# A change to a kernel

A Trainium2 kernel in Tile. Each change is traced through the code before it is run; then its result is given, and at the end why.

## The inputs

From the reference program:

~~~python
D_MODEL = 1024
BATCH = 1
SEQ = 1024
DEPTH = 1
GLA_HEADS = 4
GLA_DK = D_MODEL // 2
GLA_DV = D_MODEL
GLA_HK = GLA_DK // GLA_HEADS
GLA_HV = GLA_DV // GLA_HEADS
GLA_RANK = 16
GLA_TAU = 16.0
GLA_CHUNK = 64
SB_HEADS = 8
SB_WIDTH = D_MODEL
SB_HD = SB_WIDTH // SB_HEADS
SB_BLOCK = 128
N_BRANCH = 2
EPS = 1e-6
SPLIT_SIZES = [GLA_DK, GLA_DK, GLA_DV, GLA_DV, GLA_RANK,
               SB_WIDTH, SB_WIDTH, SB_WIDTH, SB_WIDTH, N_BRANCH * D_MODEL]
SPLIT_IDX = [int(v) for v in np.cumsum(SPLIT_SIZES)[:-1]]
IN_COLS = int(sum(SPLIT_SIZES))
kernel_name = "gla_stickbreaking_gated_hybrid"
_drawn_inputs = setup_inputs
def setup_inputs(seed: int = 0) -> dict:
    key = jax.random.key(seed)
    ks = jax.random.split(key, 12)
    f = jnp.float32
    x = jax.random.normal(ks[0], (BATCH, SEQ, D_MODEL), f)
    norm_g = 1.0 + 0.02 * jax.random.normal(ks[1], (D_MODEL,), f)
    w_in = jax.random.normal(ks[2], (D_MODEL, IN_COLS), f) * D_MODEL ** -0.5
    w_dec_up = jax.random.normal(ks[3], (GLA_RANK, GLA_DK), f) * GLA_RANK ** -0.5
    b_dec = 0.1 * jax.random.normal(ks[4], (GLA_DK,), f)
    gla_norm_g = 1.0 + 0.02 * jax.random.normal(ks[5], (GLA_HV,), f)
    w_pa = jax.random.normal(ks[6], (GLA_DV, D_MODEL), f) * GLA_DV ** -0.5
    w_pb = jax.random.normal(ks[7], (SB_WIDTH, D_MODEL), f) * SB_WIDTH ** -0.5
    b_gate = 0.01 * jax.random.normal(ks[8], (N_BRANCH * D_MODEL,), f)
    w_o = jax.random.normal(ks[9], (D_MODEL, D_MODEL), f) * D_MODEL ** -0.5
    final_g = 1.0 + 0.02 * jax.random.normal(ks[10], (D_MODEL,), f)
    return {"x": x, "norm_g": norm_g, "w_in": w_in, "w_dec_up": w_dec_up, "b_dec": b_dec,
            "gla_norm_g": gla_norm_g, "w_pa": w_pa, "w_pb": w_pb, "b_gate": b_gate,
            "w_o": w_o, "final_g": final_g}
def setup_inputs(seed=0):
    import zlib
    import numpy as np
    out = dict(_drawn_inputs(seed))
    spreads = {}
    factors = {'norm_g': 3.724, 'b_dec': 4.247, 'gla_norm_g': 23.771, 'b_gate': 27.805, 'final_g': 8.518}
    for name, (base, spread) in spreads.items():
        noise = np.random.default_rng([zlib.crc32(name.encode()), seed]).standard_normal(out[name].shape)
        drawn = base * np.exp(spread * noise) if base else spread * noise
        out[name] = __import__('jax').numpy.asarray(drawn.astype(out[name].dtype))
    for name, factor in factors.items():
        out[name] = (out[name] * factor).astype(out[name].dtype)
    return out
~~~

## The kernel

This version passes the check below. Parts that the changes do not touch are left out, as marked.

~~~python
import math
from contextlib import ExitStack
import concourse.bass as bass
import concourse.tile as tile
from concourse import mybir
from concourse._compat import with_exitstack
from concourse.masks import make_identity
F32 = mybir.dt.float32
F32R = mybir.dt.float32r
AF = mybir.ActivationFunctionType
ALU = mybir.AluOpType
PSUM = bass.MemoryType.PSUM
P = 128
T = 1024
D = 1024
KB = D // P
NT = T // P
HALF = 512
EPS = 1e-6
GLA_H = 4
SB_H = 8
DV = 256
# ... lines 23 to 25 left out
RANK = 16
C_GQ, C_GK, C_GV, C_GG, C_GR = 0, 512, 1024, 2048, 3072
C_SQ, C_SK, C_SV, C_SG, C_MA, C_MB = 3088, 4112, 5136, 6160, 7184, 8208
SB_PLAN = [0, 0, 0, 1, 0, 0, 1, 0]
BANKS = {"pp": 3, "z": 2}
WARM = (13, 4)
GLA_AT = 63
EDGE = 224
SCRATCH = 1024
class Line:
    def __init__(self, items):
        self.items = list(items)
    def run(self, n=None):
        while self.items and (n is None or n > 0 or not self.items[0][1]):
            f, unit = self.items.pop(0)
            f()
            if unit and n is not None:
                n -= 1
class Pairs:
    def __init__(self, jobs, late):
# ... lines 46 to 55 stand in the diff
            nxt = self.jobs[i + 1] if i + 1 < len(self.jobs) else None
            if u == 0:
                self.jobs[i]["split"][3]()
            elif nxt and u in (2, 4, 6):
                nxt["split"][u // 2 - 1]()
            if u == 1 and i + 2 < len(self.jobs):
                self.jobs[i + 2]["load"]()
            due = self.late.pop(0) if self.late else None
            self.jobs[i]["unit"](u)
            if due:
                due()
            self.at += 1
            if n is not None:
                n -= 1
@with_exitstack
def hybrid_layer(ctx: ExitStack, tc: tile.TileContext, x, norm_g, w_in, w_up, b_dec,
                 gla_g, w_pa, w_pb, b_gate, w_o, final_g, out):
    nc = tc.nc
# ... lines 74 to 76 left out
    edge = ctx.enter_context(tc.tile_pool(name="edge", bufs=1, side="right"))
    edge.tile([P, EDGE // 4], F32, tag="edge", name="edge")
    const = ctx.enter_context(tc.tile_pool(name="const", bufs=1))
    dram = ctx.enter_context(tc.tile_pool(name="dram", bufs=1, space=bass.MemoryType.DRAM))
    ps = ctx.enter_context(tc.tile_pool(name="ps", bufs=2, space=PSUM))
    sw = ctx.enter_context(tc.tile_pool(name="sw", bufs=3, reuse_waits="tile"))
    ev = ctx.enter_context(tc.tile_pool(name="ev", bufs=5, reuse_waits="tile"))
    hp = ctx.enter_context(tc.tile_pool(name="hp", bufs=1, side="right", reuse_waits="tile"))
    def dram_set(nm, count, shape, dt=F32):
        return [dram.tile(shape, dt, tag=f"{nm}{i}", name=f"d_{nm}{i}") for i in range(count)]
    d_q, d_k = (dram_set(nm, SB_H, [P, 2, T]) for nm in "qk")
    d_v = dram_set("v", SB_H, [P, NT, 2, P])
    d_sg = dram_set("sg", SB_H, [P, T])
    d_osb = dram_set("osb", SB_H, [P, T])
    d_gq, d_gk, d_e1, d_e2 = (dram_set(nm, GLA_H, [P, T]) for nm in ("gq", "gk", "e1", "e2"))
    d_gv = dram_set("gv", GLA_H, [P, NT, 2, DV])
    d_gg = dram_set("gg", GLA_H, [P, 2, T])
    d_ogl = dram_set("ogl", 2, [P, 2, GLA_H, T])
    d_ga, d_gb, d_ma = (dram_set(nm, KB, [P, T]) for nm in ("ga", "gb", "ma"))
    d_a21 = dram_set("a21", 2, [P, 4, HALF])
    d_t = dram_set("t", 8, [P, 4, HALF])
    d_s = {nm: dram_set("s" + nm, 2, [P, 2, HALF]) for nm in ("S3", "A22")}
    ident = const.tile([P, P], F32, tag="ident", name="ident")
    make_identity(nc, ident)
    warm = ps.tile([P, HALF], F32, tag="av", name="warm", bufs=1)
    def keep_warm(n):
        for _ in range(n):
# ... lines 104 to 108 left out
    def load_cols(vrow):
# ... lines 110 to 112 left out
        pt = ps.tile([P, HALF], F32, tag="tr", name="vcol_ps")
        nc.tensor.transpose(pt[:, 0:22], vrow, ident[0:22, 0:22])
        nc.vector.tensor_copy(vcol, pt[:, 0:22])
    def split(src, hi, lo, eng=nc.vector):
        nc.scalar.activation(hi, src, AF.Copy)
        eng.tensor_sub(lo, src, hi.bitcast(F32))
    def half(n):
        return slice(n * HALF, (n + 1) * HALF)
    def raw_tile():
        return sw.tile([P, KB, DV], F32, tag="raw", name="raw", bufs=2)
    def w_tile(s):
        return sw.tile([P, KB, P], F32R, tag="w" + s, name="w" + s)
    def load_w(w, c0, eng=nc.vector, raw=None):
        raw = raw_tile()[:, :, 0:P] if raw is None else raw
        nc.sync.dma_start(raw, w[:, c0:c0 + P].rearrange("(k p) c -> p k c", p=P))
        hi, lo = w_tile("h"), w_tile("l")
        split(raw, hi, lo, eng)
        return hi, lo
    def load_w256(w, c0):
        raw = raw_tile()
        nc.sync.dma_start(raw, w[:, c0:c0 + DV].rearrange("(k p) c -> p k c", p=P))
        res = []
        for i in range(2):
            hi, lo = (w_tile(s).rearrange("p k c -> p (k c)").rearrange("p (k c) -> p k c", c=DV) for s in "hl")
            split(raw[:, 4 * i:4 * i + 4], hi, lo)
            res.append((hi, lo))
        return res
    def proj_t(w, quads, n, tag="pp"):
        whi, wlo = w
        pt = ps.tile([P, HALF], F32, tag=tag, name=tag, bufs=BANKS[tag])
# ... lines 143 to 149 left out
    def proj_n(ws, quads, tb, n=DV, early=False):
        pt = ps.tile([P, HALF], F32, tag="pp", name="pp", bufs=3)
        cs = slice(tb % 4 * P, (tb % 4 + 1) * P)
        ops = {}
        for kb in range(KB):
            q = quads[tb // 4, kb % 2]
            h_, l_ = q[0][:, kb // 2, cs], q[1][:, kb // 2, cs]
            whi, wlo = ws(kb)
            ops[kb] = (h_, whi), (h_, wlo), (l_, whi)
        order = ([(kb, i) for half_ in ((0, 2, 1, 3), (4, 6, 5, 7)) for i in (0, 2, 1) for kb in half_] if early else
                 [(kb, i) for kb in range(KB) for i in range(3)])
        for k, (kb, i) in enumerate(order):
            nc.tensor.matmul(pt[:, 0:n], *ops[kb][i], start=k == 0, stop=k == 3 * KB - 1)
        return pt[:, 0:n]
    def rows_of(ws):
        return lambda kb: (ws[kb // 4][0][:, kb % 4], ws[kb // 4][1][:, kb % 4])
    def rstd_of(ssq, inv_n, r):
        nc.vector.tensor_scalar(r, ssq, inv_n, EPS, op0=ALU.mult, op1=ALU.add)
        nc.gpsimd.tensor_tensor(r, r, nhalf, op=ALU.pow)
    def pair_job(w, c0, evict, before=None):
        t = {}
        def load():
            raw = raw_tile()
            nc.sync.dma_start(raw, w[:, c0:c0 + DV].rearrange("(k p) c -> p k c", p=P))
            b = raw.rearrange("p (j two) (e c) -> p two e j c", two=2, c=P)
            tt = sw.tile([P, 4, 4, P], F32, tag="tt", name="tt", bufs=1)
            t2, t1, t3, t4 = (tt[:, i] for i in range(4))
# ... lines 177 to 180 left out
            t["b"], t["tt"] = b, tt
        def two(nm, src):
            hi, lo = (w_tile(s).rearrange("p k c -> p (k c)").rearrange("p (e j c) -> p e j c", e=2, c=P)
                      for s in "hl")
            split(src, hi, lo)
            for e in range(2):
                t[nm[e]] = (hi[:, e], lo[:, e])
        def b22():
            hi, lo = (sw.tile([P, 4, P], F32R, tag="d" + s, name="d" + s, bufs=1) for s in "hl")
            split(t["b"][:, 1, 1], hi, lo)
            t["B22"] = hi, lo
        splits = [lambda: two(("B11", "B21"), t["b"][:, :, 0]), lambda: two(("T2", "T1"), t["tt"][:, 0:2]),
                  b22, lambda: two(("T3", "T4"), t["tt"][:, 2:4])]
        def product(bank, b, a, first=False):
            if first:
                t[bank] = ps.tile([P, HALF], F32, tag="pp", name="pp", bufs=3)
            pt, (bh, bl), (ah, al) = t[bank], t[b], comb[a]
            for j in range(4):
                nc.tensor.matmul(pt, bh[:, j], ah[:, j], start=first and j == 0, stop=False, skip_group_check=True)
                nc.tensor.matmul(pt, bh[:, j], al[:, j], start=False, stop=False, skip_group_check=True)
                nc.tensor.matmul(pt, bl[:, j], ah[:, j], start=False, stop=j == 3, skip_group_check=True)
        def keep(nm, bank):
            t[nm] = ev.tile([P, HALF], F32, tag="f", name="f")
            nc.scalar.activation(t[nm], t[bank], AF.Copy)
        def unit(u):
            if before:
                before(u)
            if u == 0:
                product("x", "B11", "A11", first=True)
                keep("s1", "x")
            elif u == 1:
                product("y", "B21", "A12", first=True)
                evict(0, 0, t["y"], t["s1"])
            elif u == 2:
                product("x", "T2", "S2")
                keep("s2", "x")
            elif u == 3:
                product("z", "T1", "S1", first=True)
                keep("s5", "z")
            elif u == 4:
                product("x", "T3", "S3")
                evict(1, 1, t["x"], t["s5"])
            elif u == 5:
                product("z", "B22", "S4")
                evict(1, 0, t["z"], t["s2"])
            else:
                product("x", "T4", "A22")
                evict(0, 1, t["x"], None)
        return lambda: {"load": load, "split": splits, "unit": unit}
    def total(bank, add):
        if add is None:
            return bank
        nc.vector.tensor_add(add, bank, add)
        return add
    def stage():
        return ev.tile([P, 2, HALF], F32R, tag="o", name="o", bufs=3)
    def quarter(pool, nm, tag):
        return tuple(pool.tile([P, 4, HALF], F32R, tag=tag + s, name=nm + s, bufs=1) for s in "hl")
    SIDE = {(0, 0): "a11", (0, 1): "a12", (1, 1): "a22"}
    def quads_in(last_pool, nm):
        q = {k: quarter(hp, nm + tag, tag) for k, tag in SIDE.items()}
        q[1, 0] = quarter(last_pool, nm + "a21", "a21")
        return q
    a21b = ctx.enter_context(tc.tile_pool(name="a21b", bufs=1, side="right", reuse_waits="tile"))
    s_ctx = ExitStack()
    sp = s_ctx.enter_context(tc.tile_pool(name="sp", bufs=1, side="right", reuse_waits="tile"))
    SLOTS = ["a21h", "a21l", "s1h", "s1l", "s3h", "s3l", "s4h", "s4l"]
    def slot(i, shape, name, dt=F32):
        n = math.prod(shape[1:])
        return ((a21b if i < 2 else sp).tile([P, 4, HALF], dt, tag=SLOTS[i], name=name, bufs=1)
                .rearrange("p a b -> p (a b)")[0:shape[0], 0:n])
    a21_ctx = ExitStack()
    a21p = a21_ctx.enter_context(tc.tile_pool(name="a21p", bufs=1, side="right", reuse_waits="tile"))
    hq = quads_in(a21p, "h")
    comb = {"A11": hq[0, 0], "A12": hq[0, 1], "A22": hq[1, 1]}
    rcode = const.tile([P, NT, RANK], F32, tag="rcode", name="rcode")
    VR = DV + RANK
    vst = {}
    vend = const.tile([P, SB_H, NT], F32, tag="vend", name="vend")
    def store_v(key, i, tb):
        if tb % 2:
            nc.sync.dma_start(d_gv[i][:, tb - 1:tb + 1], vst.pop((key, tb // 2)).bitcast(F32))
    def v_stage(key, tb):
        if tb % 2 == 0:
# ... lines 265 to 283 stand in the diff
            nc.sync.dma_start(raw[:, :, DV:VR], rows[:, C_GR:C_GR + RANK].rearrange("(k p) c -> p k c", p=P))
            return raw, hi, lo
        xss, rs = {}, {}
        def norm_a(tb):
            ssq = p0.tile([P, 1], F32, tag="ssq", name="ssq")
            xs = xss[tb] = p0.tile([P, D], F32, tag="xs", name="xs")
            nc.scalar.activation(xs, xts[tb], AF.Square, accum_out=ssq)
            r = rs[tb] = p0.tile([P, 1], F32, tag="r", name="r")
            rstd_of(ssq, 1.0 / D, r)
        def by_parity(a):
            return a.rearrange("p (j two c) -> p two j c", two=2, c=P)
        def norm_b(tb, g=None):
            out_, in_, gain = ((xss[tb], xts[tb], gb) if g is None else
                               (by_parity(a)[:, g] for a in (xss[tb], xts[tb], gb)))
            nc.vector.scalar_tensor_tensor(out_, in_, rs[tb], gain, op0=ALU.mult, op1=ALU.mult)
        ws0 = [load_vr(0)]
        load_x(1)
# ... lines 301 to 306 stand in the diff
            split(pt[:, 0:DV], st[:, 0], st[:, 1])
            store_v(0, 0, tb)
            nc.vector.tensor_copy(rcode[:, tb], pt[:, DV:VR])
        def turn_x(tb, gs=(0, 1)):
            xs = by_parity(xss[tb])
            for g in gs:
                pt = ps.tile([P, HALF], F32, tag="tr", name="tr")
                for j in range(4):
                    nc.tensor.transpose(pt[:, j * P:(j + 1) * P], xs[:, g, j], ident)
                cs = slice(tb % 4 * P, (tb % 4 + 1) * P)
                q = hq[tb // 4, g]
                split(pt.rearrange("p (a b) -> p a b", a=4), q[0][:, :, cs], q[1][:, :, cs])
        with tc.manual_schedule(engines={mybir.EngineType.Activation, mybir.EngineType.DVE}):
            norm_a(0)
            (raw0, hi0, lo0), (raw1, hi1, lo1) = ws0
            norm_b(0, 0)
            norm_b(0, 1)
            xs = by_parity(xss[0])
            pts = []
            for g in range(2):
                pt = ps.tile([P, HALF], F32, tag="tr", name="tr")
                for j in range(4):
                    nc.tensor.transpose(pt[:, j * P:(j + 1) * P], xs[:, g, j], ident)
                pts.append(pt.rearrange("p (a b) -> p a b", a=4))
                nc.scalar.activation(hq[0, g][0][:, :, 0:P], pts[g], AF.Copy)
            nc.vector.tensor_copy(hi0, raw0)
            keep_warm(WARM[1])
            for g in range(2):
                nc.vector.tensor_sub(hq[0, g][1][:, :, 0:P], pts[g], hq[0, g][0][:, :, 0:P].bitcast(F32))
            norm_a(1)
            nc.vector.tensor_sub(lo0, raw0, hi0.bitcast(F32))
            nc.scalar.activation(hi1, raw1, AF.Copy)
            norm_b(1, 0)
            nc.vector.tensor_sub(lo1, raw1, hi1.bitcast(F32))
            norm_b(1, 1)
            ws0 = [w[1:] for w in ws0]
            for tb in range(1, NT):
                if tb + 1 < NT:
                    norm_a(tb + 1)
                turn_x(tb)
# ... lines 347 to 420 stand in the diff
            o = stage()
            split(v, o[:, 0], o[:, 1])
            nc.sync.dma_start(dst[2 * i + J][:, :, half(n)], o.bitcast(F32))
        return pair_job(w_in, c0 + i * DV, evict)
    def gqk_pair(c0, i, scale, d_e, dst):
        es = {}
        def before(u):
            if u in (0, 3, 4, 5):
                J, n = {0: (0, 0), 3: (1, 1), 4: (1, 0), 5: (0, 1)}[u]
                es[J, n] = ev.tile([P, HALF], F32, tag="f", name="f")
                nc.sync.dma_start(es[J, n], d_e[2 * i + J][:, half(n)])
        def evict(J, n, bank, add):
            h, e = 2 * i + J, es.pop((J, n))
            nc.vector.scalar_tensor_tensor(e, total(bank, add), scale, e, op0=ALU.mult, op1=ALU.mult)
            nc.sync.dma_start(dst[h][:, half(n)], e)
        return pair_job(w_in, c0 + i * DV, evict, before)
    def silu(v, dst):
        o = stage().bitcast(F32)
        nc.scalar.activation(o[:, 0], v, AF.Sigmoid)
        nc.vector.tensor_mul(o[:, 1], v, o[:, 0])
        nc.sync.dma_start(dst, o[:, 1])
    def gg_pair(h):
        return pair_job(w_in, C_GG + h * DV,
                        lambda J, n, bank, add: silu(total(bank, add), d_gg[h][:, J, half(n)]))
    def merge_pair(c0, i, dst):
        def evict(J, n, bank, add):
            if add is None:
                add = ev.tile([P, HALF], F32, tag="f", name="f")
                nc.scalar.activation(add, bank, AF.Copy)
            else:
                total(bank, add)
            nc.sync.dma_start(dst[2 * i + J][:, half(n)], add)
        return pair_job(w_in, c0 + i * DV, evict)
    def merge_gate(o, src, b0, eb, n):
        nc.sync.dma_start(o, src[eb][:, half(n)])
        nc.scalar.activation(o, o, AF.Sigmoid, bias=vcol[:, b0 + eb:b0 + eb + 1])
    def sg_pair(i):
        return pair_job(w_in, C_SG + i * DV,
                        lambda J, n, bank, add: silu(total(bank, add), d_sg[2 * i + J][:, half(n)]))
    def sv_pair(i):
        held = []
        def evict(J, n, bank, add):
            if add is None:
                add = ev.tile([P, HALF], F32, tag="f", name="f")
                nc.scalar.activation(add, bank, AF.Copy)
            else:
                total(bank, add)
            h = 2 * i + J
            nc.vector.tensor_copy(vend[:, h, 4 * n:4 * n + 4], add[:, P - 1:HALF:P])
            held.append((J, n, h, add))
# ... lines 471 to 473 left out
        def diff(J, n, h, add):
            d = ev.tile([P, HALF], F32, tag="f", name="f")
            nc.vector.tensor_sub(d[:, 1:HALF], add[:, 0:HALF - 1], add[:, 1:HALF])
            if n:
                nc.vector.tensor_sub(d[:, 0:1], vend[:, h, 3:4], add[:, 0:1])
            else:
                nc.vector.tensor_scalar(d[:, 0:1], add[:, 0:1], -1.0, None, op0=ALU.mult)
            def turn():
                pt = ps.tile([P, HALF], F32, tag="tr", name="tr")
                for b in range(4):
                    nc.tensor.transpose(pt[:, b * P:(b + 1) * P], d[:, b * P:(b + 1) * P], ident)
                o = stage()
                split(pt, o[:, 0], o[:, 1])
                for e in range(2):
                    nc.sync.dma_start(d_v[h][:, 4 * n:4 * n + 4, e],
                                      o[:, e].bitcast(F32).rearrange("p (b c) -> p b c", c=P))
            late.append(turn)
# ... lines 491 to 505 stand in the diff
    nc.sync.dma_start(wup, w_up)
    wst = dq.tile([P, GLA_H * P], F32R, tag="wst", name="wst")
    rst = dq.tile([P, T], F32R, tag="rst", name="rst")
    rmask = dq.tile([P, T], F32, tag="rmask", name="rmask")
    nc.gpsimd.memset(wst.bitcast(F32), 0.0)
    nc.gpsimd.memset(rst.bitcast(F32), 0.0)
    nc.gpsimd.memset(rmask, 1.0)
    nc.gpsimd.memset(ch3(rmask)[:, :, 0:1], 0.0)
    U, E = {}, {}
    def stack(dst, src, rows):
        for r0, part in zip((0, 32, 64), rows):
            if part == "h":
                nc.scalar.activation(dst[r0:r0 + RANK], src, AF.Copy)
        r0 = 32 * rows.index("l")
        nc.vector.tensor_sub(dst[r0:r0 + RANK], src, dst[0:RANK].bitcast(F32))
    def code(n):
        if n == 0:
            stack(wst, wup, "hlh")
        pt = ps.tile([P, HALF], F32, tag="tr", name="tr")
# ... lines 525 to 527 left out
    def logit(h):
        U[h], E[h] = (dq.tile([P, T], F32, tag=t, name=t, bufs=2) for t in "ue")
        for n in range(2):
            pt = ps.tile([P, HALF], F32, tag="tr", name="tr")
            nc.tensor.matmul(pt, wst[:, h * P:(h + 1) * P], rst[:, half(n)], start=True, stop=True)
            nc.vector.tensor_scalar(U[h][:, half(n)], pt, vcol[:, 16 + h:17 + h], None, op0=ALU.add)
# ... lines 534 to 539 left out
    def decay_d(h):
        nc.vector.scalar_tensor_tensor(E[h], U[h], 0.0, E[h], op0=ALU.min, op1=ALU.subtract)
    def decay_e(h):
        nc.vector.tensor_tensor_scan(U[h], rmask, E[h], 0.0, op0=ALU.mult, op1=ALU.add)
# ... lines 544 to 555 left out
    manual = ExitStack()
    manual.enter_context(tc.manual_schedule(engines={mybir.EngineType.Activation, mybir.EngineType.DVE}))
    for jobs in djobs:
        for fn, h in jobs:
            fn(h)
        pairs.run(1)
    dq_ctx.close()
    wt = {}
    tq_ctx = ExitStack()
    tq = tq_ctx.enter_context(tc.tile_pool(name="tq", bufs=4, reuse_waits="tile"))
    def t_load(k, two):
        if two == 0:
            wt[k] = tq.tile([P, 4, HALF], F32, tag="t", name="t")
        rows = slice((2 * (k % 4) + two) * P, (2 * (k % 4) + two + 1) * P)
        if k < 4:
            for e in range(2):
                nc.sync.dma_start(wt[k][:, 2 * two + e].rearrange("p (i c) -> p i c", c=P),
                                  w_pb[rows].rearrange("p (i e c) -> p e i c", e=2, c=P)[:, e])
        else:
            nc.sync.dma_start(wt[k][:, 2 * two:2 * two + 2], w_o[rows].rearrange("p (h c) -> p h c", h=2))
    def t_sum(k, i):
        dst, x1, x2_ = ((0, 1, 0), (1, 3, 1), (3, 3, 0), (2, 2, 3))[i]
        nc.vector.tensor_sub(wt[k][:, dst], wt[k][:, x1], wt[k][:, x2_])
    def t_store(k, i):
        nc.sync.dma_start(d_t[k][:, 2 * i:2 * i + 2], wt[k][:, 2 * i:2 * i + 2])
    tjobs = [[] for _ in range(GLA_AT - len(djobs))]
    for k in range(8):
        at = 4 * k
        for i in range(2):
            tjobs[at + i].append((t_load, (k, i)))
            tjobs[at + 9 + i].append((t_store, (k, i)))
        for i in range(4):
            tjobs[at + 6 + i // 2].append((t_sum, (k, i)))
    for jobs in tjobs:
        pairs.run(1)
        for fn, args in jobs:
            fn(*args)
    manual.close()
    tq_ctx.close()
    gl_ctx = ExitStack()
    gv = gl_ctx.enter_context(tc.tile_pool(name="gv", bufs=2, reuse_waits="tile"))
# ... lines 597 to 604 left out
    steps = [(h, b) for h in range(GLA_H) for b in range(NT)]
    def split2(src, shape, tag, bufs=2):
        hi = gv.tile(shape, F32R, tag=tag + "h", name=tag + "h", bufs=bufs)
        lo = gv.tile(shape, F32R, tag=tag + "l", name=tag + "l", bufs=bufs)
        split(src, hi, lo)
        return hi, lo
    def gl_head(h):
        ends = ebl[:, h].rearrange("p (b two) -> p b two", two=2)
        fac = gv.tile([P, 3, NT, 2], F32, tag="fac", name="fac")
# ... lines 614 to 619 left out
    def gl_half(h, m):
# ... lines 621 to 625 left out
        nc.gpsimd.tensor_mul(ch3(q2), ch3(qe),
                             gh[h]["fac"][:, 1, 4 * m:4 * m + 4].rearrange("p b two -> p (b two)")
                             .unsqueeze(2).to_broadcast([P, 8, CH]))
        ghalf[h, m] = {"qe": qe, "q2": q2, "ke": ke}
    def gl_load(h, b):
        v = gv.tile([P, 2, DV], F32R, tag="v", name="v", bufs=3)
        nc.sync.dma_start(v.bitcast(F32), d_gv[h][:, b])
# ... lines 633 to 635 left out
    def gl_local(h, b):
        t, q, fac = gblk[h, b], ghalf[h, b // 4], gh[h]["fac"]
        c = b % 4 * P
        ts = slice(c, c + P)
        a = am[b % 2]
        pa = ps.tile([P, HALF], F32, tag="z", name="pa")
        nc.tensor.matmul(pa[0:CH, 0:P], q["ke"][:, c:c + CH], q["q2"][:, ts], start=True, stop=True)
# ... lines 643 to 647 left out
        if b:
            t["qs"] = split2(q["q2"][:, ts], [P, P], "qs")
        if b + 1 < NT:
            k2 = gv.tile([P, 2, CH], F32, tag="k2", name="k2", bufs=1)
            nc.vector.tensor_mul(k2, ch3(q["ke"][:, ts]),
                                 fac[:, 0, b].unsqueeze(2).to_broadcast([P, 2, CH]))
            pt = ps.tile([P, HALF], F32, tag="tr", name="tr")
            nc.tensor.transpose(pt[:, 0:P], k2.rearrange("p two t -> p (two t)"), ident)
            t["kn"] = split2(pt[:, 0:P], [P, P], "kn")
    def mm3(dst, a, b, start=True, stop=True):
        nc.tensor.matmul(dst, a[0], b[0], start=start, stop=False)
        nc.tensor.matmul(dst, a[0], b[1], start=False, stop=False)
        nc.tensor.matmul(dst, a[1], b[0], start=False, stop=stop)
    def gl_out(h, b):
        t, st_ = gblk[h, b], gh[h]
        if b + 1 < NT:
            pu = ps.tile([P, HALF], F32, tag="z", name="pu")
            mm3(pu[:, 0:DV], t["kn"], t["v"])
        po = ps.tile([P, HALF], F32, tag="av", name="po", bufs=1)
        mm3(po[:, 0:DV], t["am"], t["v"], stop=b == 0)
        if b:
            mm3(po[:, 0:DV], t["qs"], st_["Ss"], start=False)
        if b == 0:
            S = st_["S"] = gv.tile([P, DV], F32, tag="S", name="S", bufs=1)
            nc.vector.tensor_copy(S, pu[:, 0:DV])
        elif b + 1 < NT:
            S = st_["S"]
            nc.vector.scalar_tensor_tensor(S, S, st_["fac"][:, 2, b, 0:1], pu[:, 0:DV],
                                           op0=ALU.mult, op1=ALU.add)
        if b + 1 < NT:
            st_["Ss"] = split2(S, [P, DV], "Ss", 1)
        on = t["on"] = gv.tile([P, DV], F32, tag="on", name="on", bufs=1)
        ssq = gv.tile([P, 1], F32, tag="ssq", name="ssq")
        nc.scalar.activation(on, po[:, 0:DV], AF.Square, accum_out=ssq)
        r = gv.tile([P, 1], F32, tag="r", name="r")
        rstd_of(ssq, 1.0 / DV, r)
        nc.vector.tensor_scalar(on, po[:, 0:DV], r, None, op0=ALU.mult)
    def gl_gate(h, b):
        t = gblk.pop((h, b))
        pt = ps.tile([P, HALF], F32, tag="tr", name="tr")
        for j in range(2):
            js = slice(j * P, (j + 1) * P)
            nc.tensor.transpose(pt[:, js], t["on"][:, js], ident)
        for j in range(2):
            js = slice(j * P, (j + 1) * P)
            nc.vector.scalar_tensor_tensor(t["g"][:, j], pt[:, js], vcol[:, 20 + j:21 + j], t["g"][:, j],
                                           op0=ALU.mult, op1=ALU.mult)
        o = stage()[:, :, 0:DV].rearrange("p s (e c) -> p s e c", e=2)
        split(t["g"], o[:, 0], o[:, 1])
# ... lines 697 to 700 left out
    pairs.run(4)
    gl_load(*steps[1])
    gl_local(*steps[0])
    pairs.run(2)
    for s, (h, b) in enumerate(steps):
# ... lines 706 to 712 left out
        pairs.run(4)
# ... lines 714 to 716 left out
    pairs.run(3)
    gl_gate(*steps[-1])
    gl_ctx.close()
    sl_ctx, sr_ctx = ExitStack(), ExitStack()
    sl = sl_ctx.enter_context(tc.tile_pool(name="sl", bufs=2, reuse_waits="tile"))
    qts, kts, vts = {}, {}, {}
    def load_head(h):
        kts[h] = sl.tile([P, 2, T], F32R, tag="k", name="k")
        nc.sync.dma_start(kts[h].bitcast(F32), d_k[h])
        vts[h] = [sl.tile([P, NT // 2, 2, P], F32R, tag="v", name="v", bufs=3) for _ in range(2)]
        for i, v in enumerate(vts[h]):
            nc.sync.dma_start(v.bitcast(F32), d_v[h][:, 4 * i:4 * i + 4])
    def load_q(h, m):
        if m < 2:
            t = sw.tile([P, 4, P], F32R, tag="d" + "hl"[m], name="q", bufs=1).rearrange("p a c -> p (a c)")
# ... lines 732 to 734 left out
        nc.sync.dma_start(t.bitcast(F32), d_q[h][:, :, m * DV:(m + 1) * DV])
        for e in range(2):
            qts[h, 2 * m + e] = t[:, :, e * P:(e + 1) * P]
    steps = [(h, i) for h in range(SB_H) for i in range(NT)]
    pairs.run(7 * len(pairs.jobs) - 4 - pairs.at)
    hq[1, 0] = quarter(a21b, "ha21", "a21")
    for i in range(2):
        nc.sync.dma_start(hq[1, 0][i].bitcast(F32), d_a21[i])
    load_head(0)
    pairs.run()
    for m in range(3):
        load_q(0, m)
    s_ctx.close()
    sb = sr_ctx.enter_context(tc.tile_pool(name="sb", bufs=2, side="right", reuse_waits="tile"))
# ... lines 749 to 753 left out
    wraw = raw_tile()
    near = [(sw.tile([P, 4 * HALF], F32R, tag="tt", name="ath", bufs=1),
             sw.tile([P, 4 * HALF], F32R, tag="raw", name="atl", bufs=2)),
            tuple(sb.tile([P, 13 * P], F32R, tag="at" + s, name="at" + s, bufs=1) for s in "hl")]
    near = [[a[:, 0:13 * P].rearrange("p (b c) -> p b c", c=P) for a in pair] for pair in near]
    far = [sb.tile([P, 4, HALF], F32R, tag="af" + s, name="af" + s, bufs=1) for s in "hl"]
# ... lines 760 to 762 left out
    def scores(h, i):
# ... lines 764 to 766 left out
        om = bets[h, i] = sb.tile([P, T], F32, tag="be", name="be", bufs=4)
        npc = 1 if L <= HALF else 2
        w = L // npc
        for pc in reversed(range(npc)):
            zt = ps.tile([P, HALF], F32, tag="z", name="z")
            n = max(w, 2 * P)
            ksl = slice(pc * w, pc * w + n)
# ... lines 774 to 779 left out
    def turn(h, i):
        be = bets.pop((h, i))
        g, q = divmod(i, 4)
        L = (i + 1) * P
        def go(tag, keys, dst):
            pt = ps.tile([P, HALF], F32, tag=tag, name=tag, bufs=BANKS.get(tag, 2))
            for b, k in enumerate(keys):
                c = T - L + k * P
                nc.tensor.transpose(pt[:, b * P:(b + 1) * P], be[:, c:c + P], ident)
            split(pt[:, 0:len(keys) * P].rearrange("p (a b) -> p a b", a=len(keys)), *dst)
        go("tr", range(4 * g, i + 1), [a[:, q:4 * q + 1:3] for a in near[g]])
        if g:
            go("pp", range(4), [a[:, :, q * P:(q + 1) * P] for a in far])
    def values(h, g):
# ... lines 794 to 796 left out
        pav = ps.tile([P, HALF], F32, tag="av", name="av", bufs=1)
        ops = [(k, pav, far[0][:, k], far[1][:, k]) for k in range(4)] if g else []
# ... lines 799 to 802 left out
        for s, (k, out_, ah, al) in enumerate(ops):
            vh, vl = (v[k // 4][:, k % 4, e] for e in range(2))
            first, last = s == 0, s == len(ops) - 1
# ... lines 806 to 814 left out
    def reload_dma(srcs, key, ns=(0, 1)):
        raw = raws[key] = raw_tile().rearrange("p a b -> p (a b)")[:, 0:2 * len(ns) * HALF].rearrange(
            "p (e t) -> p e t", e=2)
        for e, s in enumerate(srcs):
            nc.sync.dma_start(raw[:, e], s[:, ns[0] * HALF:(ns[-1] + 1) * HALF])
    def reload_split(quads, key, j, ns=(0, 1)):
        raw = raws.pop(key)
# ... lines 822 to 827 left out
    def load(w, c0, key):
        def go():
            raw = wk.pop(0) if wk else None
            ws[key] = load_w(w, c0, raw=raw)
            if raw is not None:
                wk.append(raw)
# ... lines 834 to 850 left out
    def o_dma(n):
        def go():
            for e in range(2):
                nm = f"a{n + 1}{e + 1}"
                oq[n, e] = quarter(a21b if nm == "a21" else hp, "o" + nm, nm)
                for i in range(2):
                    nc.sync.dma_start(oq[n, e][i].bitcast(F32), d_ogl[e][:, i, :, half(n)])
        return (go, False)
    line = [gate_load(6), gate_load(7), gate(6, 0), gate(7, 0), o_dma(0), gate(6, 1), pa_load(0), gate(7, 1), o_dma(1),
# ... lines 860 to 863 left out
    st = Line(line)
# ... lines 865 to 887 left out
    px = ctx.enter_context(tc.tile_pool(name="px", bufs=1, side="right", reuse_waits="tile"))
    pq = ctx.enter_context(tc.tile_pool(name="pq", bufs=1, reuse_waits="tile"))
# ... lines 890 to 892 left out
    mo = mo_ctx.enter_context(tc.tile_pool(name="mo", bufs=1, reuse_waits="tile"))
# ... lines 894 to 912 left out
    def sums(pre, js, nms, eng):
        for j in js:
            for nm in nms:
                x1, x2_, fn, where = {"S1": ("A21", "A22", ALU.add, None), "S3": ("A11", "A21", ALU.subtract, "A21"),
                                      "S2": ("S1", "A11", ALU.subtract, "A11" if pre else "A22"),
                                      "S4": ("A12", "S2", ALU.subtract, "A12")}[nm]
                dst = oraw[pre + where, j] if where else mo_tile("A22" if pre == "" else "N", j)
                eng.tensor_tensor(dst, oraw[pre + x1, j], oraw[pre + x2_, j], op=fn)
                oraw[pre + nm, j] = dst
    def o_load(nm, tag="raw"):
        raw = (raw_tile().rearrange("p k c -> p (k c)") if tag == "raw" else
               sw.tile([P, 4, 4, P], F32, tag="tt", name="tt", bufs=1).rearrange("p q a c -> p (q a c)"))
# ... lines 925 to 929 left out
        elif core in WQ:
# ... lines 931 to 941 left out
    def o_ends(nm, js):
        if nm not in op:
            op[nm] = (in_w() if nm == "bT3" else quarter(po[0], "wT4", "ad") if nm == "T4" else
                      place(PLACES[nm], nm))
        if isinstance(js, int):
            src = oraw[nm, js] if (nm, js) in oraw else oraw[nm][:, js]
            return (*(a[:, js] for a in op[nm]), src)
        i = js[0]
        hi, lo = op[nm][i] if isinstance(op[nm], list) else (a[:, 2 * i:2 * i + 2] for a in op[nm])
        return hi, lo, oraw[nm][:, 2 * i:2 * i + 2]
    def o_hi(nm, js):
        hi, _, src = o_ends(nm, js)
        nc.scalar.activation(hi, src, AF.Copy)
    def o_lo(nm, js):
        hi, lo, src = o_ends(nm, js)
# ... lines 957 to 992 left out
    def a_product(u, i):
        a, b_ = (op["b" + nm] for nm in PRODUCTS[u])
        first = u in (0, 1, 3)
        if u in (1, 3):
            za[i] = (ps.tile([P, HALF], F32, tag="av", name="za", bufs=1) if u == 3 and i == 3 else
                     ps.tile([P, HALF], F32, tag="pp", name="pp", bufs=3))
        bank = za[i] if u in (1, 3, 5) else xa[i]
# ... lines 1000 to 1004 left out
    OUT = {1: (0, 0, "A11", "A11"), 4: (1, 1, "A22", "N"), 5: (1, 0, "A12", "A12"), 6: (0, 1, "A21", "A21")}
# ... lines 1006 to 1024 left out
    def a_merge(u, i):
        if u not in OUT:
            return
        _, _, nm, where = OUT[u]
        o = gates.pop((u, i))
        bank = xa[i] if u in (4, 6) else za[i]
        if u != 6:
            t = kept["z", i] if u == 4 else kept[i]
            nc.vector.tensor_add(t, bank, t)
            bank = t
# ... lines 1035 to 1040 left out
    py = []
# ... lines 1042 to 1052 left out
        for J in range(2):
# ... lines 1054 to 1072 left out
        for nm, js in parts.get(k, []):
            o_hi(nm, js)
    def los(k):
        for nm, js in parts.get(k, []):
# ... lines 1077 to 1084 left out
    manual = ExitStack()
    manual.enter_context(tc.manual_schedule(engines={mybir.EngineType.Activation, mybir.EngineType.DVE,
                                                     mybir.EngineType.PE}))
# ... lines 1088 to 1109 left out
    def fresh_bank():
        return ps.tile([P, HALF], F32, tag="pp", name="pp", bufs=3)
    def add(n, t, J, bank):
# ... lines 1113 to 1115 left out
        junk = ps.tile([P, HALF], F32, tag="av", name="junk", bufs=1)
# ... lines 1117 to 1134 left out
        n, J = WHERE[u]
        add(n, t, J, zb.pop(t) if u in (1, 4) else zb[t] if u == 3 else xb[t])
# ... lines 1137 to 1153 left out
    def item(u, t):
        if u in (1, 3):
            zb[t] = fresh_bank()
        bank = zb[t] if u in (1, 3, 4) else xb[t]
# ... lines 1158 to 1163 left out
    for k, it in enumerate(items):
# ... lines 1165 to 1178 left out
        if k == 13:
            mo_ctx.close()
            po.append(ctx.enter_context(tc.tile_pool(name="po", bufs=1, side="right", reuse_waits="tile")))
            py.append(ctx.enter_context(tc.tile_pool(name="py", bufs=1, reuse_waits="tile")))
# ... lines 1183 to 1188 left out
def kernel(**inputs):
# ... lines 1190 to 1193 left out
    arrays, args = {}, []
    for name in _INS:
        a = np.ascontiguousarray(inputs[name])
        arrays[f"in_{name}_dram"] = a
        args.append(nc.dram_tensor(f"in_{name}_dram", a.shape, mybir.dt.from_np(a.dtype),
                                   kind="ExternalInput").ap())
    args.append(nc.dram_tensor("out_0_dram", (1, T, D), F32, kind="ExternalOutput").ap())
# ... lines 1201 to 1204 left out
~~~

## The check

Each version is built for the chip and then run in the instruction-level simulator with its race detector on. The run must end, and the outputs must be finite and agree with the reference within bounds. A version can fail by a data race, a semaphore race, a deadlock, NaN or inf, wrong values, a read of memory that it has not written, or a refusal by the build. The simulator fills memory that was never written with NaN and refuses most reads of bytes that still belong to an earlier tile. Tile gives a tile its slot at its first write; tiles of one tag take their slots in the order in which the code first writes them, while other ready work may be reordered; a deadlock over slots is found when the kernel is built.

## Change 1, to the kernel above

~~~diff
--- before.py
+++ after.py
@@ -46,10 +46,7 @@
         self.jobs = [j() for j in jobs]
         self.late = late
         self.at = 0
-        for j in self.jobs[:2]:
-            j["load"]()
-        for s in range(3):
-            self.jobs[0]["split"][s]()
+        self.first = [j["load"] for j in self.jobs[:2]] + self.jobs[0]["split"][:3]
     def run(self, n=None):
         while self.at < 7 * len(self.jobs) and (n is None or n > 0):
             i, u = divmod(self.at, 7)
@@ -265,19 +262,49 @@
             vst[key, tb // 2] = (stage().rearrange("p a b -> p (a b)")
                                  .rearrange("p (t s c) -> p t s c", t=2, s=2))
         return vst[key, tb // 2][:, tb % 2]
+    VH = 3 * DV // 2
+    VPRODUCTS = [("A11", "B11"), ("A12", "B21"), ("A22", "T4"), ("S1", "T1"), ("S2", "T2"), ("S4", "B22"), ("S3", "T3")]
+    vq, vsp = {}, {}
+    def vq_tile(nm):
+        if nm == "B11":
+            t = sw.tile([P, 4, 4, P], F32, tag="tt", name="vq", bufs=1).rearrange("p a b c -> p (a b c)")
+        elif nm in ("B22", "T2", "s5", "p7"):
+            return vw.tile([P, 4, VH], F32, tag="s5" if nm == "T2" else nm, name=nm)
+        else:
+            t = raw_tile().rearrange("p k c -> p (k c)")
+        return t[:, 0:4 * VH].rearrange("p (j c) -> p j c", c=VH)
+    def vq_load(nm):
+        vq[nm] = vq_tile(nm)
+        c0 = C_GV + DV + (nm[2] == "2") * VH
+        nc.sync.dma_start(vq[nm], w_in[:, c0:c0 + VH].rearrange("(j two p) c -> two p j c", two=2, p=P)[nm[1] == "2"])
+    def vq_split(u, jp):
+        src = vq[VPRODUCTS[u][1]][:, 2 * jp:2 * jp + 2]
+        hi, lo = (w_tile(s).rearrange("p k c -> p (k c)")[:, 0:2 * VH].rearrange("p (j c) -> p j c", c=VH) for s in "hl")
+        split(src, hi, lo)
+        vsp[u, jp] = hi, lo
+    def vq_sum(nm):
+        x1, x2_, where = {"T1": ("B12", "B11", "B11"), "T2": ("B22", "T1", None), "T4": ("B21", "T2", "B21"),
+                          "T3": ("B22", "B12", "B12")}[nm]
+        dst = vq[where] if where else vq_tile(nm)
+        nc.vector.tensor_sub(dst, vq[x1], vq[x2_])
+        vq[nm] = dst
+    def whole(dst, q, j):
+        nc.gpsimd.tensor_add(dst, q[0][:, j].bitcast(F32), q[1][:, j].bitcast(F32))
+    VW_AT = {4: (0, 0), 5: (0, 1), 6: (1, 0)}
+    w11 = None
     with tc.tile_pool(name="p0", bufs=3, reuse_waits="tile") as p0:
         gb = p0.tile([P, D], F32, tag="gb", name="gb", bufs=1)
         xts, xpair = {}, {}
         def load_x(tb):
             if tb % 2 == 0:
-                xpair[tb // 2] = slot(tb // 2, [P, 2 * D], "xt")
+                xpair[tb // 2] = slot((4, 5, 2, 3)[tb // 2], [P, 2 * D], "xt")
             xts[tb] = xpair[tb // 2][:, tb % 2 * D:(tb % 2 + 1) * D]
             nc.sync.dma_start(xts[tb], x2[tb * P:(tb + 1) * P, :])
         load_x(0)
         nc.sync.dma_start(gb, norm_g.partition_broadcast(P))
         def load_vr(i):
             raw = raw_tile().rearrange("p a b -> p (a b)")[:, 0:4 * VR].rearrange("p (k c) -> p k c", c=VR)
-            hi, lo = (slot(4 + 2 * i + s, [P, 4 * VR], "vw", F32R).rearrange("p (k c) -> p k c", c=VR)
+            hi, lo = (slot((6, 0)[i] + s, [P, 4 * VR], "vw", F32R).rearrange("p (k c) -> p k c", c=VR)
                       for s in range(2))
             rows = w_in[4 * i * P:(4 * i + 4) * P, :]
             nc.sync.dma_start(raw[:, :, 0:DV], rows[:, C_GV:C_GV + DV].rearrange("(k p) c -> p k c", p=P))
@@ -301,6 +328,8 @@
         ws0.append(load_vr(1))
         for tb in range(2, NT):
             load_x(tb)
+        for nm in ("B11", "B21", "B12"):
+            vq_load(nm)
         def first_v(tb):
             pt = proj_n(rows_of(ws0), hq, tb, VR, early=tb == 0)
             st = v_stage(0, tb)
@@ -347,74 +376,22 @@
                 if tb + 1 < NT:
                     norm_b(tb + 1)
                 first_v(tb - 1)
+                if tb >= 4:
+                    if tb == 4:
+                        w11 = slot(4, [P, 4 * HALF], "w11").rearrange("p (j t) -> p j t", j=4)
+                    whole(w11[:, tb - 4], hq[0, 0], tb - 4)
+                if tb in VW_AT:
+                    vq_split(*VW_AT[tb])
             first_v(NT - 1)
         load_cols(p0.tile([22, P], F32, tag="vrow", name="vrow", bufs=1))
     v_ctx = ExitStack()
-    vw = v_ctx.enter_context(tc.tile_pool(name="vw", bufs=2, reuse_waits="tile"))
-    vws, vraw = {}, {}
-    def v_load(c0, key):
-        vraw[key] = raw_tile()
-        nc.sync.dma_start(vraw[key], w_in[:, c0:c0 + DV].rearrange("(k p) c -> p k c", p=P))
-    def v_split(key, i):
-        hi, lo = ((vw.tile([P, 4, DV], F32R, tag="v" + s, name="v" + s) if i else
-                   w_tile(s).rearrange("p k c -> p (k c)").rearrange("p (k c) -> p k c", c=DV)) for s in "hl")
-        split(vraw[key][:, 4 * i:4 * i + 4], hi, lo)
-        vws.setdefault(key, []).append((hi, lo))
-    def v_unit(i, tb):
-        st = v_stage(i, tb)
-        split(proj_n(rows_of(vws[i]), hq, tb), st[:, 0], st[:, 1])
-        store_v(i, i, tb)
+    vw = v_ctx.enter_context(tc.tile_pool(name="vw", bufs=1, reuse_waits="tile"))
     def ch3(a):
         return a.rearrange("p (c t) -> p c t", t=CH)
     ebl = const.tile([P, GLA_H, NCH], F32, tag="ebl", name="ebl")
-    vjobs = [(i, C_GV + i * DV) for i in range(1, GLA_H)]
-    v_load(vjobs[0][1], vjobs[0][0])
-    v_load(vjobs[1][1], vjobs[1][0])
-    vline = []
-    for i, (key, _) in enumerate(vjobs):
-        for tb in range(NT):
-            vline.append((lambda key=key, tb=tb: v_unit(key, tb), True))
-            if tb in (3, 4) and i + 1 < len(vjobs):
-                vline.append((lambda key=vjobs[i + 1][0], a=tb - 3: v_split(key, a), False))
-            if tb == 5 and i + 2 < len(vjobs):
-                vline.append((lambda job=vjobs[i + 2]: v_load(job[1], job[0]), False))
-    st = Line(vline)
-    f = {}
-    def fresh(nm):
-        f[nm] = ev.tile([P, HALF], F32, tag="f", name="f")
-        return f[nm]
-    def whole(nm, q, j):
-        return lambda: nc.gpsimd.tensor_add(fresh(nm), q[0][:, j].bitcast(F32), q[1][:, j].bitcast(F32))
-    def sum2(nm, a, b, op=ALU.subtract):
-        return lambda: nc.gpsimd.tensor_tensor(fresh(nm), f[a], f[b], op=op)
-    def part(nm, j):
-        def go():
-            if nm not in comb:
-                comb[nm] = quarter(a21b, nm, "a21") if nm == "S2" else quarter(sp, nm, nm.lower())
-            split(f[nm], comb[nm][0][:, j], comb[nm][1][:, j])
-        return go
-    line = [[] for _ in range(25)]
-    for j in range(4):
-        ops = [whole("a21", hq[1, 0], j), whole("a22", hq[1, 1], j), sum2("S1", "a21", "a22", ALU.add),
-               whole("a11", hq[0, 0], j), sum2("S3", "a11", "a21"), sum2("S2", "S1", "a11"),
-               whole("a12", hq[0, 1], j), sum2("S4", "a12", "S2")]
-        at = [(8 * j + i) * 22 // 32 for i in range(8)]
-        for i, op in enumerate(ops):
-            line[at[i]].append(op)
-        for i, nm in ((2, "S1"), (4, "S3"), (5, "S2"), (7, "S4")):
-            line[at[i] + 2].insert(0, part(nm, j))
-    manual = ExitStack()
-    manual.enter_context(tc.manual_schedule(engines={mybir.EngineType.Activation, mybir.EngineType.DVE}))
-    for a in range(2):
-        v_split(vjobs[0][0], a)
-    st.run(1)
+    vq_load("B22")
     for i, s in enumerate("hl"):
         nc.sync.dma_start(d_a21[i], hq[1, 0][i].bitcast(F32))
-    for ops in line:
-        for op in ops:
-            op()
-        st.run(1)
-    manual.close()
     def qk_pair(c0, i, dst):
         def evict(J, n, bank, add):
             v = total(bank, add)
@@ -491,15 +468,120 @@
         return pair_job(w_in, C_SV + i * DV, evict)
     def gla_qk(i):
         return [gqk_pair(C_GQ, i, inv_sqrt, d_e1, d_gq), gqk_pair(C_GK, i, 1.0, d_e2, d_gk)]
-    st.run()
-    v_ctx.close()
-    a21_ctx.close()
     late = []
     pairs = Pairs([merge_pair(C_MA, i, d_ga) for i in range(3)] +
                   gla_qk(0) + [gg_pair(0), gg_pair(1)] + gla_qk(1) + [gg_pair(2), gg_pair(3)] +
                   [f for i in range(4) for f in (qk_pair(C_SQ, i, d_q), qk_pair(C_SK, i, d_k))] +
                   [sg_pair(i) for i in range(3)] + [merge_pair(C_MB, i, d_gb) for i in range(4)] +
                   [sv_pair(i) for i in range(4)] + [merge_pair(C_MA, 3, d_ga)], late)
+    def four(i, nm):
+        return slot(i, [P, 4 * HALF], nm).rearrange("p (j t) -> p j t", j=4)
+    w1, w12, x21 = four(7, "w1"), four(5, "w12"), {}
+    s1 = four(6, "s1")
+    def h_sum(nm, j):
+        if nm == "S1":
+            a22, x21[j] = (ev.tile([P, HALF], F32, tag="f", name="f") for _ in range(2))
+            whole(a22, hq[1, 1], j)
+            whole(x21[j], hq[1, 0], j)
+            nc.gpsimd.tensor_add(w1[:, j], x21[j], a22)
+        elif nm == "S3":
+            nc.gpsimd.tensor_sub(x21[j], w11[:, j], x21[j])
+        elif nm == "S2":
+            nc.gpsimd.tensor_sub(w11[:, j], w1[:, j], w11[:, j])
+        else:
+            whole(w12[:, j], hq[0, 1], j)
+            nc.gpsimd.tensor_sub(w12[:, j], w12[:, j], w11[:, j])
+    def h_split(nm, j):
+        if nm not in comb:
+            comb[nm] = quarter(a21b, nm, "a21") if nm == "S2" else quarter(sp, nm, nm.lower())
+        src = {"S1": lambda: w1[:, j], "S2": lambda: w11[:, j], "S3": lambda: x21[j], "S4": lambda: w12[:, j]}[nm]()
+        split(src, comb[nm][0][:, j], comb[nm][1][:, j])
+    def v_put(n, J, t, c):
+        o = stage()[:, :, 0:VH]
+        split(c, o[:, 0], o[:, 1])
+        tb = 4 * n + t
+        for h, c0, o0, w in (((1, 0, 0, DV), (2, 0, DV, P)) if J == 0 else ((2, P, 0, P), (3, 0, P, DV))):
+            nc.sync.dma_start(d_gv[h][:, tb, :, c0:c0 + w], o[:, :, o0:o0 + w].bitcast(F32))
+    vx = [ps.tile([P, HALF], F32, tag=tag, name="vx")[:, 0:VH] for tag in ("z", "z", "tr", "tr")]
+    vy, keep4 = {}, {}
+    def v_bank(u, t):
+        if u in (0, 4, 6):
+            return vx[t]
+        if u != 5:
+            vy[t] = (ps.tile([P, HALF], F32, tag="av", name="vy", bufs=1) if t == 3 else
+                     ps.tile([P, HALF], F32, tag="pp", name="pp", bufs=3))[:, 0:VH]
+        return vy[t]
+    def v_item(u, jp, t, bank):
+        (ah, al), (bh, bl) = comb[VPRODUCTS[u][0]], vsp[u, jp]
+        ts = slice(t * P, (t + 1) * P)
+        for i in range(2):
+            j = 2 * jp + i
+            nc.tensor.matmul(bank, ah[:, j, ts], bh[:, i], start=u < 4 and j == 0, stop=False, skip_group_check=True)
+            nc.tensor.matmul(bank, ah[:, j, ts], bl[:, i], start=False, stop=False, skip_group_check=True)
+            nc.tensor.matmul(bank, al[:, j, ts], bh[:, i], start=False, stop=j == 3, skip_group_check=True)
+    def v_evict(u, t):
+        if u == 0:
+            nc.scalar.activation(s1[:, t, 0:VH], vx[t], AF.Copy)
+        elif u == 1:
+            nc.vector.tensor_add(s1[:, t, 0:VH], vy[t], s1[:, t, 0:VH])
+            v_put(0, 0, t, s1[:, t, 0:VH])
+        elif u in (2, 3):
+            nm = ("p7", "s5")[u - 2]
+            if t == 0:
+                keep4[nm] = vq_tile(nm)
+            nc.scalar.activation(keep4[nm][:, t], vy[t], AF.Copy)
+        elif u == 5:
+            c = sw.tile([P, 4, P], F32, tag="d" + "hl"[t % 2], name="c", bufs=1).rearrange("p a c -> p (a c)")[:, 0:VH]
+            nc.scalar.activation(c, vy[t], AF.Copy)
+            nc.vector.tensor_add(c, vx[t], c)
+            v_put(0, 1, t, c)
+        elif u == 6:
+            for J, nm in ((1, "s5"), (0, "p7")):
+                c = keep4[nm][:, t]
+                nc.vector.tensor_add(c, vx[t], c)
+                v_put(1, J, t, c)
+    due = {k: [] for k in range(60)}
+    def at(k, fn, *args):
+        due[k].append((fn, args))
+    for k, nm in ((0, "T1"), (2, "T2"), (6, "T4"), (14, "T3")):
+        at(k, vq_sum, nm)
+    at(5, vq_split, 1, 1)
+    for u in range(2, 7):
+        at(8 * u - 7, vq_split, u, 0)
+        at(8 * u - 3, vq_split, u, 1)
+    for nm, ks in (("S1", (16, 18, 20, 22)), ("S2", (26, 28, 31, 33)), ("S4", (34, 36, 39, 41)), ("S3", (42, 44, 46, 47))):
+        for j in range(4):
+            at(ks[j], h_split, nm, j)
+    for u in range(7):
+        if u != 4:
+            for t in range(4):
+                due[8 * u + 5 + t].insert(0, (v_evict, (u, t)))
+    for k, fn in zip((40, 46, 49, 53, 55), pairs.first):
+        at(k, fn)
+    manual = ExitStack()
+    manual.enter_context(tc.manual_schedule(engines={mybir.EngineType.Activation, mybir.EngineType.DVE,
+                                                     mybir.EngineType.PE}))
+    for j in range(4):
+        h_sum("S1", j)
+    for j in range(4):
+        h_sum("S3", j)
+        h_sum("S2", j)
+    for j in range(4):
+        h_sum("S4", j)
+    for k in range(60):
+        if k < 56:
+            u, r = divmod(k, 8)
+            jp, t = divmod(r, 4)
+            if jp == 0:
+                bank = v_bank(u, t)
+            else:
+                bank = vx[t] if u in (0, 4, 6) else vy[t]
+            v_item(u, jp, t, bank)
+        for fn, args in due[k]:
+            fn(*args)
+    manual.close()
+    v_ctx.close()
+    a21_ctx.close()
     dq_ctx = ExitStack()
     dq = dq_ctx.enter_context(tc.tile_pool(name="dq", bufs=1, reuse_waits="tile"))
     wup = dq.tile([RANK, GLA_H * P], F32, tag="wup", name="wup")
~~~

### Trace

1. The diff, hunk by hunk:
 - `Pairs.__init__`: the two loads and three splits of the first job are stored in `self.first` instead of run.
 - New `VH`=384, `VPRODUCTS`, `vq_*`, `whole`: a seven-product scheme for v heads 1 to 3. Tags `tt`, `raw`, `wh/wl` in `sw`, and `B22`, `s5`, `p7` in `vw`.
 - `slot` indices: x pairs go to 4,5,2,3; `load_vr` to 6,7 and 0,1.
 - In `p0`: `vq_load` of B11, B21, B12; `whole(w11…)` for tb 4..7; `vq_split` at tb 4,5,6.
 - Old v line and old sum line removed; `vw` becomes `bufs=1`; `vq_load("B22")`.
 - `st.run()` and the early pool closes removed; `h_sum`, `h_split`, `v_put`, `v_item`, `v_evict`, the `due` table and a 60-step loop under a manual schedule of Activation, DVE and PE are added. PSUM tags z, tr, pp, av.

2. Algebra. T1=B12-B11, T2=B22-T1, T4=B21-T2, T3=B22-B12; S1=A21+A22, S2=S1-A11, S3=A11-A21, S4=A12-S2. u=1 gives A11B11+A12B21. u=5 adds `vx` (A11B11+S2T2) to `vy` (S1T1+S4B22). u=6 adds `vx` with S3T3 to `s5` (S1T1) and to `p7` (A22T4). These are the four output quarters. In `h_sum`, S3 reads `w11` before S2 overwrites it, for each j. The arithmetic closes.

3. Output columns. J=0 covers v columns 256..639: head 1 whole, head 2 columns 0..127. J=1 covers 640..1023: head 2 columns 128..255, head 3 whole. `(1, 0, 0, DV), (2, 0, DV, P)` and `(2, P, 0, P), (3, 0, P, DV)` agree, and `tb = 4 * n + t` agrees.

4. PSUM. `vx` takes z,z,tr,tr; `vy` takes three pp and av: eight banks. Does a new `vy` outrun its eviction? u=2 begins at k=16 and u=1 is evicted at 13..16; `vy[3]` is needed again at 19. Closed. Accumulation: `start=u < 4 and j == 0` on the first matmul only; u=4, 6 and 5 continue in a bank that nothing else writes in between. The Trainium skill's PSUM page allows a synchronised read in the middle of a group and accumulates where the bit is set, so the u=3 copy followed by u=5's matmuls is sound.

5. Weight tiles `wh/wl`, bufs=3. Number splits m=2u+jp. Split m is issued at k=4m-7 for m≥3 and takes the slot of m-3, last read at 4(m-3)+3=4m-9. m=3: k=5, slot read through k=3. m=8: k=25, slot read through 23. m=13: k=45, through 43. `pairs.first` continues with m=14 at 49 and m=15 at 53. Closed.

6. `raw` and `tt`. B21 (later T4) is last read at k=13, B12 (later T3) at 45, B11 (later T1) at 21. The pair loads come at 40 and 46, after those reads. B11's halves are split at tb 4 and 5, before T1 overwrites it; B21's second half is split at k=5, before T4 at k=6. The sums inside `load` are in left-out lines 177-180, so how the second `tt` waits is not judged.

7. Slots. `w11` (s3h) takes over x pair 0, whose reads end with `norm_b(1, 1)`. `s1` and `w1` (s4h, s4l) are finished by k=16 and 22, apart from GpSimd's S2 sums, which the S2 splits at 26..33 follow; comb S4 is first written at 34. `w12` is last read at 41; comb S3 is first written at 42. `ev` tag f holds four `x21` and one `a22`: five of five. Closed.

8. `dh/dl`: `c` for t=2 takes t=0's slot, whose last reader is the DVE subtract in the earlier `v_put`; `b22` comes at 55. Closed.

9. `vw` with bufs=1. Its tags:
 - `B22`: one tile.
 - `p7`: one tile, first written at k=21.
 - `s5`: two tiles, by `tag="s5" if nm == "T2" else nm`.

 T2 is written by `at(k=2, vq_sum, "T2")`, `where` being None. The tile `s5` is created in `v_evict(3, 0)`: `if t == 0: keep4[nm] = vq_tile(nm)`, then written by `nc.scalar.activation(keep4[nm][:, t], vy[t], AF.Copy)`. Is T2 dead by then?

10. Readers of T2: T4's sum at k=6; `vq_split(4, 0)` at 8·4-7=25; `vq_split(4, 1)` at 8·4-3=29, since `VPRODUCTS[4]` is `("S2", "T2")`. `v_evict(3, 0)` is due at 8·3+5+0=29. Both fall in `due[29]`, so order inside the list decides.

11. The loop `at(8 * u - 3, vq_split, u, 1)` appends the split first. The later loop does `due[8 * u + 5 + t].insert(0, (v_evict, (u, t)))`, putting the eviction at the front. At k=29, therefore, `v_evict(3, 0)` is emitted before `vq_split(4, 1)`.

12. Can the scheduler swap them? Both begin with a ScalarE `activation`: the eviction's copy into `s5`, and `split`'s `nc.scalar.activation(hi, src, AF.Copy)` from T2[:, 2:4]. The loop runs inside `manual_schedule` with Activation and DVE named, so the ScalarE order is the written order. The `s5` copy needs the only slot of tag `s5`. That slot frees after all accesses of T2, including the split's ScalarE copy and its DVE subtract. The copy stands behind the waiting instruction in the same queue, and the subtract needs the copy's result. This is a cycle, independent of timing.

13. Space: `vw` grows from 16384 to 3·6144=18432 B. Printed tiles with `a21p` open: sw 53248, ev 22528, hp 49152, a21b 16384, sp 49152, a21p 16384, edge 224, printed const tiles about 1664, vw 18432: 227168 B. Against 229376 less `SCRATCH`=1024, that is at most 228352, which leaves at most 1184 B. It fits as far as printed; small const tiles in left-out lines could matter, but nothing printed exceeds the limit.

14. Forecast. Arithmetic, banks, weight tiles and slots close; space is tight without a shown overflow. The cycle on tag `s5` at k=29 holds on every schedule: the u=3 eviction waits for T2's slot while T2's last split waits behind it on ScalarE. The build should report a deadlock over slots.

Verdict before the run: it deadlocks (chance of passing: 4 in 100).

### Result

The version deadlocked.

~~~text
DeadlockException: Deadlock detected!
Tile tr_1346 (needed by I-1347, InstMatmult from kernel.py::608) is waiting for a slot of tag 'tr' (without tag= or offset=, a tile's tag is its name) of pool 'ps' (bufs=2); all of that tag's slots are held by vx_705, vx_706.
Tile raw_1187 (needed by I-1188, InstDMACopy from kernel.py::170) is waiting for a slot of tag 'raw' (without tag= or offset=, a tile's tag is its name) of pool 'sw' (bufs=2); all of that tag's slots are held by raw_1110, raw_252.
Tile ha21h_7559 (needed by I-7561, InstDMACopy from kernel.py::824) is waiting for a slot of tag 'a21h' of pool 'a21b' (bufs=1); all of that tag's slots are held by S2h_990.
Tile ha21l_7560 (needed by I-7562, InstDMACopy from kernel.py::824) is waiting for a slot of tag 'a21l' of pool 'a21b' (bufs=1); all of that tag's slots are held by S2l_991.
Tile s5_1015 (needed by I-1016, InstActivation from kernel.py::532) is waiting for a slot of tag 's5' (without tag= or offset=, a tile's tag is its name) of pool 'vw' (bufs=1); all of that tag's slots are held by T2_764.
If the tiles on a line above must be live at the same time, raise bufs= for their tag or give some of them another tag.
  line 1283, in kernel: with tile.TileContext(nc) as tc:
~~~

## Trying a fix

Steps 9 to 12 found it: `s5_1015` waits for the one slot of tag `s5`, held by `T2_764`, whose last split follows that eviction at k=29. The split must come before it. A second slot of 6144 B would not fit in step 13's 1184 B.

~~~diff
--- before.py
+++ after.py
@@ -549,5 +549,5 @@
     for u in range(2, 7):
         at(8 * u - 7, vq_split, u, 0)
-        at(8 * u - 3, vq_split, u, 1)
+        at(8 * u - 4, vq_split, u, 1)
     for nm, ks in (("S1", (16, 18, 20, 22)), ("S2", (26, 28, 31, 33)), ("S4", (34, 36, 39, 41)), ("S3", (42, 44, 46, 47))):
         for j in range(4):
~~~

T2's second split moves to k=28, ahead of the copy into `s5` at 29. Odd weight splits now come at k=4m-8, still after the slot's last matmul at 4m-9, so three buffers suffice. No space is added. The other waiting tiles in the message look like followers. The remaining risk is the printed space estimate, or a numerical or left-out-line fault hidden by the deadlock. Chance of passing: 86 in 100.

The patched version passed the check.

The check confirms that moving the T2 split ahead of the eviction cures the deadlock, and that space and values hold there; the patched version was not run on a chip. The edit also moves the second splits of u=2, 3, 5 and 6 by one step, which the fault did not need. The forecast's "Odd weight splits now come at k=4m-8" holds for m=5 to 13 only: m=3 stays at k=5 and m=15 at 53.

## Why change 1 failed

Under a manual schedule, no access of the tile that holds the slot may stand behind the new tile's first write on an ordered engine, or depend on an instruction that stands behind it; this follows from slots that are taken at the first write and freed only after every access of the old tile, and from engines held to written order. Before the change `vw` had `bufs=2`, and `v_split` took a third key's tiles during the second key's units, when every unit of the first key had already been written.

On a chip. The build stops while the instructions are being ordered, so no program exists and nothing reaches a chip.

The trace in hindsight. Steps 9 to 12 decided it, and the message names the pair that they found.

Step 13 leaned on left-out lines for the small const tiles and for what `SCRATCH` means. Step 6 left the second `tt` open because the `load` sums are not printed. The patched version keeps these pools, banks and loads, so the check did not object to the tight space or to the second `tt`.

To carry over. When a change makes a tile take the slot of an earlier tile of its tag inside a manual schedule, list the accesses of the earlier tile and the first write of the new one, and see that no such access stands behind that write on its ordered engine or depends on an instruction that does, also through another engine's written order. Where both fall in the same step, read the order inside that step's list, `insert(0, ...)` included.
